# A change to a kernel

A Trainium2 kernel in raw Bass. Each change is traced through the code before it is run; then its result is given, and at the end why.

## The inputs

From the reference program:

~~~python
D_MODEL = 1024
BATCH = 1
SEQ = 1024
DEPTH = 1
DEC_BATCH = 8
DEC_SEQ = 1
PAST_LEN = 4096
PAGE_SIZE = 128
HEAD_DIM = 64
N_HEADS = D_MODEL // HEAD_DIM
MIX_WIDTH = N_HEADS * HEAD_DIM
NSA_HEADS = N_HEADS // 2
SB_HEADS = N_HEADS - NSA_HEADS
NSA_KV_HEADS = 2
NSA_GROUP = NSA_HEADS // NSA_KV_HEADS
CMP_BLOCK = 32
CMP_STRIDE = 16
CMP_HIDDEN = 2 * HEAD_DIM
SEL_BLOCK = 64
N_SEL = 16
N_LOCAL_FORCED = 2
WINDOW = 512
Q_BLOCK = 128
SEL_Q_BLOCK = 64
D_FF = ((8 * D_MODEL + 3 * 256 - 1) // (3 * 256)) * 256
ROPE_THETA = 10000.0
EPS = 1e-6
NEG = -1e30
Q_NSA_W = NSA_HEADS * HEAD_DIM
KV_NSA_W = 3 * 2 * NSA_KV_HEADS * HEAD_DIM
GATE_W = 3 * NSA_HEADS
SB_W = 3 * SB_HEADS * HEAD_DIM
OFF_KV = Q_NSA_W
OFF_GATE = OFF_KV + KV_NSA_W
OFF_SB = OFF_GATE + GATE_W
PROJ_W = OFF_SB + SB_W
kernel_name = 'hymba_nsa_stickbreaking_decode_step'
~~~

The reference program's inputs, by name, type and shape:

~~~text
x_prompt: float32 [1, 1024, 1024]
x_sample: float32 [8, 1, 1024]
cache_nsa_kv: float32 [1, 320, 128, 4, 2, 64]
cache_sb_kv: float32 [1, 320, 128, 2, 8, 64]
state_nsa_window: float32 [1, 8, 512, 2, 2, 64]
page_table: int32 [8, 32]
g_attn: float32 [1, 1024]
w_in: float32 [1, 1024, 2840]
g_q: float32 [1, 64]
g_k: float32 [1, 3, 64]
w_cmp1_k: float32 [1, 2048, 128]
w_cmp2_k: float32 [1, 128, 64]
pe_cmp_k: float32 [1, 32, 64]
w_cmp1_v: float32 [1, 2048, 128]
w_cmp2_v: float32 [1, 128, 64]
pe_cmp_v: float32 [1, 32, 64]
g_out_nsa: float32 [1, 8, 64]
g_out_sb: float32 [1, 8, 64]
w_out: float32 [1, 1024, 1024]
g_ffn: float32 [1, 1024]
w_gate_up: float32 [1, 1024, 5632]
w_down: float32 [1, 2816, 1024]
~~~

## The kernel

This version passes the check below. Parts that the changes do not touch are left out, as marked.

~~~python
import math
from contextlib import ExitStack
import numpy as np
import concourse.bass as bass
from concourse import mybir
F32 = mybir.dt.float32
F32R = mybir.dt.float32r
BF16 = mybir.dt.bfloat16
I32 = mybir.dt.int32
U32 = mybir.dt.uint32
ALU = mybir.AluOpType
ACT = mybir.ActivationFunctionType
AX = mybir.AxisListType
P = 128
D = 1024
SEQ = 1024
NB = 8
PAST = 4096
PAGE = 128
NPAGE = PAST // PAGE
# ... lines 21 to 27 left out
PROJ = 2840
KT = D // P
TILES = SEQ // P
NCP = (SEQ - 32) // 16 + 1
NCS = (PAST + 1 - 32) // 16 + 1
NBLK = PAST // 64
# ... lines 34 to 36 left out
SCALE = HD ** -0.5
COLS = [(0, 512), (512, 1024), (1024, 1304), (1304, 1816), (1816, 2328), (2328, 2840)]
GATE0, SBQ0, SBK0 = 1280, 1304, 1816
# ... lines 40 to 42 left out
def constants():
# ... lines 44 to 46 left out
    rot = np.stack([np.cos(ang), np.cos(ang), -np.sin(ang), np.sin(ang)], 1).astype(np.float32)
# ... lines 48 to 54 left out
    cmask = cmask.reshape(TILES, P, 64).transpose(1, 0, 2)
# ... lines 56 to 78 left out
    return {
        "c_rot": rot.reshape(TILES + 1, P, 128), "c_ident": np.eye(P, dtype=np.float32),
# ... lines 81 to 83 left out
def project(nc, io, g):
    with ExitStack() as ctx:
        sb = lambda n, s, t=F32: ctx.enter_context(nc.sbuf_tensor(n, s, t))
        ps = lambda n, s, t=F32: ctx.enter_context(nc.psum_tensor(n, s, t))
        sem = lambda n: g["sem"](n)
        KR, PR, NPG = 6, 4, NB * NPAGE
        g["z_s"] = io["h_s"][0:2 * P].rearrange("(p a) n -> p (a n)", p=P)
        w = sb("w_in_sb", [P, KT, PROJ])
        x = sb("x_sb", [P, 2, D])
        xT = sb("xT_sb", [P, 2, KT, P])
        pj = sb("proj_sb", [P, 2, PROJ])
        junk = sb("squares_sb", [P, D])
        ss = sb("ss_sb", [P, 2, 3])
        eps = sb("eps", [P, 1])
        graw = sb("gates_raw", [P, TILES + 1, 24])
        rot = sb("rot_sb", [P, TILES + 1, 2, HD])
        gat = sb("g_attn_col", [P, KT])
        gqk = sb("g_qk_sb", [P, 14, HD])
# ... lines 102 to 108 left out
        ts_hi = sb("turned_hi", [P, 14, P], F32R)
        ts_lo = sb("turned_lo", [P, 14, P], F32R)
        ts = sb("turned_sample", [P, 14, NB])
        zd = sb("z_all", [P, NB, NH, NPAGE])
# ... lines 113 to 118 stand in the diff
        pp = ps("pp", [P, 4, 512])
        pt = ps("pt", [P, 2, 512])
        w_loaded = [sem(f"w_loaded{c}") for c in range(6)]
        c_loaded, gat_loaded, table_loaded = sem("c_loaded"), sem("gat_loaded"), sem("table_loaded")
        x_loaded = [sem("x_loaded0"), sem("x_loaded1")]
        q_loaded = [sem("q_rows_loaded0"), sem("q_rows_loaded1")]
        k_loaded = [sem(f"key_page_loaded{r}") for r in range(KR)]
        x_rooted, x_rstd, x_turned, x_ready, eps_set = map(sem, ("x_rooted", "x_rstd", "x_turned", "x_ready", "eps_set"))
# ... lines 127 to 142 stand in the diff
                def load(n):
                    R, u = rows(n), n % 2
                    if n >= 2:
                        eng.wait_ge(x_rooted, n - 1)
                        eng.wait_ge(x_turned, 2 * (n - 1))
                    src = io["x_prompt"][0, (n - 1) * P:n * P, :] if n else io["x_sample"].rearrange("b t d -> (b t) d")
                    eng.dma_start(x[0:R, u, :], src).then_inc(x_loaded[u], 16)
                def key_page(m):
                    b, p = divmod(m, NPAGE)
                    if p == 0:
                        if b >= 2:
                            eng.wait_ge(multiplied, (b - 1) * NPAGE)
                        eng.dma_start(qb[:, b % 2], io["sbq_s"][b:b + 1, :].rearrange("o n -> (o n)").partition_broadcast(P)).then_inc(q_loaded[b % 2], 16)
                    if m >= KR:
# ... lines 157 to 187 stand in the diff
                eng.wait_ge(kv_stored, 32 * NTILE)
                eng.wait_ge(sb_stored, 16 * NTILE)
                eng.wait_ge(ts_stored, 32 * TILES)
                eng.wait_ge(sample_stored, 16)
            @block.gpsimd
            def _(eng):
                def multiply(m):
                    b, p = divmod(m, NPAGE)
                    if p == 0:
                        eng.wait_ge(q_loaded[b % 2], 16 * (b // 2) + 16)
                    eng.wait_ge(k_loaded[m % KR], 16 * (m // KR) + 16)
# ... lines 199 to 204 stand in the diff
            def _(eng):
                def square(n):
                    R, u = rows(n), n % 2
                    eng.wait_ge(x_loaded[u], 16 * (n // 2 + 1))
                    eng.drain()
                    eng.activation(junk[0:R, :], x[0:R, u, :], ACT.Square, accum_out=ss[0:R, u, 0:1])
                    if n == 0:
                        eng.wait_ge(eps_set, 1)
                    if n >= 2:
                        eng.wait_ge(x_rstd, n - 1)
                    eng.drain()
                    eng.activation(ss[0:R, u, 2:3], ss[0:R, u, 0:1], ACT.Sqrt, scale=1.0 / D, bias=eps[0:R, :]).then_inc(x_rooted, 1)
                def store_rows(n):
                    R, u, t0 = rows(n), n % 2, (n - 1) * P
                    k4 = kvo[0:R, 0:4, :].rearrange("p r e -> p (r e)")
                    k2 = kvo[0:R, 4:6, :].rearrange("p r e -> p (r e)")
                    eng.wait_ge(roped, n + 1)
                    if n >= 1:
                        eng.wait_ge(kv_stored, 32 * n)
                    rv = ro[0:R, 8:14, :].rearrange("p (r j) d -> p r (j d)", j=2)
                    kv = kvo[0:R, :, :].rearrange("p (r c) e -> p r c e", c=2)
                    pv = pj[0:R, u, 512:1280].rearrange("p (r c e) -> p r c e", r=3, c=2)
                    eng.activation(kv[:, :, 0, :], rv, ACT.Copy)
                    eng.activation(kv[:, :, 1, :], pv[:, :, 1, :], ACT.Copy).then_inc(kv_copied, 1)
# ... lines 229 to 235 stand in the diff
                    eng.wait_ge(turned_saved, 4 * n + 4)
                    if n == 0:
                        eng.dma_start(io["Ts"].rearrange("(m p) t -> p m t", p=P), ts[:, :, :], allow_slow_non_contiguous=True).then_inc(sample_stored, 16)
                        return
                    for name, part in (("T_hi", ts_hi), ("T_lo", ts_lo)):
                        eng.dma_start(io[name].rearrange("(m p) t -> p m t", p=P)[:, :, t0:t0 + P], part[:, :, :].bitcast(F32)).then_inc(ts_stored, 16)
                def round_turned(n, groups):
                    if n >= 2:
                        eng.wait_ge(ts_stored, 32 * (n - 1))
                    for b in groups:
                        eng.wait_ge(turned, 4 * n + b + 1)
                        for a, e, s in PARTS[b]:
# ... lines 248 to 276 stand in the diff
                    eng.activation(sq[0:R, 0:8, :].rearrange("p h d -> p (h d)"), pj[0:R, u, 0:512], ACT.Square)
# ... lines 278 to 287 stand in the diff
                eng.activation(g["gates"][0:NB, TILES, :], graw[0:NB, TILES, :], ACT.Sigmoid)
                store_turned(TILES)
            @block.tensor
            def _(eng):
                def x_transposes(n):
                    R, u = rows(n), n % 2
                    eng.wait_ge(x_loaded[u], 16 * (n // 2 + 1))
                    for b in range(2):
                        if n >= 1:
                            eng.wait_ge(x_ready, 2 * (n - 1) + b + 1)
                        for k in range(4):
                            mm = eng.transpose(px[:, b, k * P:k * P + R], x[0:R, u, (4 * b + k) * P:(4 * b + k + 1) * P], ident[0:R, 0:R])
                        mm.then_inc(x_turned, 1)
                def head_transposes(n, groups):
                    R, u = rows(n), n % 2
                    eng.wait_ge(roped, n + 1)
                    for b in groups:
                        m = 4 * n + b
                        if m >= 2:
                            eng.wait_ge(turned_saved, m - 1)
                        for k in range(4 * b, min(4 * b + 4, 14)):
                            if k < 4:
                                src = ro[0:R, 2 * k:2 * k + 2, :]
                            elif k < 6:
                                src = ro[0:R, 2 * k + 2:2 * k + 4, :]
                            else:
                                a = SBQ0 + (k - 6) * P
                                src = pj[0:R, u, a:a + P]
                            if k < 6:
# ... lines 317 to 342 stand in the diff
                def reduce(m):
                    b, p = divmod(m, NPAGE)
                    eng.wait_ge(multiplied, m + 1)
# ... lines 346 to 356 stand in the diff
                    eng.wait_ge(x_rooted, n + 1)
                    eng.reciprocal(ss[0:R, u, 1:2], ss[0:R, u, 2:3]).then_inc(x_rstd, 1)
                def rotate(n):
                    R, u = rows(n), n % 2
                    own = list(pages(n, 3))
                    eng.wait_ge(qk_squared, n + 1)
                    eng.tensor_reduce(hss[0:R, u, 0:14], sq[0:R, :, :], AX.X, ALU.add).then_inc(qk_summed, 1)
                    for m in own[0:2]:
# ... lines 365 to 371 stand in the diff
                    kk = pj[0:R, u, 512:1280].rearrange("p (r c j d) -> p r c j d", r=3, c=2, j=2)
                    eng.tensor_tensor(r1[0:R, 0:8, :], pj[0:R, u, 0:512].rearrange("p (h d) -> p h d", d=HD), rs[:, 0:8, :], ALU.mult)
                    eng.tensor_tensor(r1[0:R, 8:14, :].rearrange("p (r j) d -> p r j d", j=2), kk[:, :, 0, :, :], rs[:, 8:14, :].rearrange("p (r j) d -> p r j d", j=2), ALU.mult)
                    for m in own[2:4]:
                        reduce(m)
                    eng.drain()
                    if n == 0:
                        eng.wait_ge(c_loaded, 16 * 16)
                    eng.tensor_tensor(r1[0:R], r1[0:R], gqk[0:R], ALU.mult)
                    for m in own[4:6]:
                        reduce(m)
                    eng.drain()
                    cos, sin = (rot[0:R, n, i, :].unsqueeze(1).broadcast_to([R, 14, HD]) for i in range(2))
                    eng.tensor_tensor(ra[0:R], r1[0:R], cos, ALU.mult)
                    swapped = r1[0:R].rearrange("p h (s d) -> p h s d", s=2)[:, :, 1::-1, :]
                    eng.tensor_tensor(rb[0:R].rearrange("p h (s d) -> p h s d", s=2), swapped, sin.rearrange("p h (s d) -> p h s d", s=2), ALU.mult)
                    if n >= 1:
                        eng.wait_ge(turned, 4 * n)
                        eng.wait_ge(kv_copied, n)
                    for m in own[6:8]:
                        reduce(m)
                    eng.drain()
                    eng.tensor_tensor(ro[0:R], ra[0:R], rb[0:R], ALU.add).then_inc(roped, 1)
                def save_turned(n, groups):
                    R = rows(n)
                    if n >= 2:
                        eng.wait_ge(ts_stored, 32 * (n - 1))
                    for b in groups:
                        if n == 0:
                            eng.wait_ge(turned, b + 1)
                        else:
                            eng.wait_ge(rounded, 4 * (n - 1) + b + 1)
                        for a, e, s in PARTS[b]:
                            src = pt[:, b % 2, :].rearrange("p (k r) -> p k r", k=4)[:, a:e, 0:R]
                            out = slice(4 * b + a, 4 * b + e)
                            if n == 0:
                                ins = eng.tensor_scalar(ts[:, out, :], src, s, None, ALU.mult)
                                continue
                            ins = eng.scalar_tensor_tensor(ts_lo[:, out, :], src, s, ts_hi[:, out, :].bitcast(F32), ALU.mult, ALU.subtract)
# ... lines 411 to 431 stand in the diff
    hold = lambda n, s, t=F32: held.enter_context(nc.sbuf_tensor(n, s, t))
    g["kc"] = hold("kc_turned_d", [P, NB, NCS])
    g["vc"] = g["late"][:, 8192:10240].rearrange("p (c x d) -> p c x d", c=2, x=NB * KVH)
# ... lines 435 to 440 left out
    with ExitStack() as ctx:
        sb = lambda n, s, t=F32: ctx.enter_context(nc.sbuf_tensor(n, s, t))
        ps = lambda n, s, t=F32: ctx.enter_context(nc.psum_tensor(n, s, t))
        sem = lambda n: g["sem"](n)
        QUARTER, HALF, FIRST, BIAS = 8 * 256, 8, 127, 65
# ... lines 446 to 449 left out
        g.update({"masks": right("masks_b", [P, 3, P], BF16), "cmask": right("cmask_b", [P, TILES, 64], BF16),
# ... lines 451 to 461 left out
        px = ps("px_c", [P, 4, 512])
# ... lines 463 to 466 left out
        w_loaded = [sem("cmp_w_loaded_k"), sem("cmp_w_loaded_v")]
# ... lines 468 to 471 left out
        turned, hidden_done, gelu_done, block_done, keys_saved, values_saved = map(
            sem, ("rows_turned_s", "hidden_done", "gelu_done", "block_done", "keys_saved", "values_saved"))
        hi_saved, rest_saved, w_rounded, w_rest = map(sem, ("rows_hi_saved", "rows_rest_saved", "cmp_w_rounded", "cmp_w_rest"))
        pe_turned, cols_zeroed, pe_rounded, pe_rest, bias_saved = map(sem, ("pe_turned", "cols_zeroed", "pe_rounded", "pe_rest", "bias_saved"))
# ... lines 476 to 478 left out
        cmaskf = g["late"][:, 10624:11136].rearrange("p (t c) -> p t c", t=TILES)
        ready_for_decode, masks_loaded = sem("decode_tables_loaded"), sem("masks_loaded")
        def load_quarter(eng, who, b, h):
            for i in OWN[who]:
                page = eng.value_load(pt[0:1, bass.ds(b * NPAGE + 8 * h + i, 1)], min_val=0, max_val=NPOOL - 1)
                half = 64 * (i % 2)
                for r in range(2):
                    rows = io["cache_nsa"][bass.ds(page * 64, 64), r, 0:256].rearrange("s (v d) -> s v d", v=4)
                    eng.dma_start(pg[half:half + 64, h, i // 2, :, r, :], rows).then_inc(rows_loaded[who][h], 16)
        def load_pages(eng, who):
            def quarter(b, h):
                if not isinstance(b, int):
                    eng.wait_ge(turned, b * 16 + 4 * h - 8)
                elif h == 3:
# ... lines 493 to 501 left out
        width = lambda b, hf: BIAS + 1 if b is None else FIRST + 1
# ... lines 503 to 516 left out
        with nc.Block() as block:
# ... lines 518 to 526 left out
            def _(eng):
                for kk, s in enumerate("kv"):
                    eng.dma_start(pe[:, kk, :], io[f"pe_cmp_{s}"][0].rearrange("(m r) d -> m (r d)", r=2)).then_inc(pe_loaded, 16)
                for k in range(4):
                    for r in range(2):
                        rows = io["nsa_p"][2 * P * k:2 * P * (k + 1), 0:256].rearrange("(p r) (v d) -> r p v d", r=2, v=4)[r]
                        eng.dma_start(pg[:, 3, k, :, r, :], rows).then_inc(prompt_loaded, 16)
                eng.dma_start(pt[:, :], io["page_table"].rearrange("b (o n) -> o (b n)", o=1)).then_inc(table_ready, 16)
                for kk, s in enumerate("kv"):
                    eng.dma_start(w1[:, kk], io[f"w_cmp1_{s}"][0].rearrange("(a j p) n -> p a j n", a=2, p=P)).then_inc(w_loaded[kk], 16)
                for kk, s in enumerate("kv"):
# ... lines 538 to 545 left out
                for name, src in (("ovl", io["c_ov"]), ("selc", io["c_sel"]), ("ranks", io["c_ranks"]), ("blk", io["c_blk"]), ("pageof", io["c_pageof"]),
                                  ("own", io["c_own"]), ("pti", io["page_table"].rearrange("b n -> n b")), ("wn", io["win_new"])):
                    eng.dma_start(d[name][...], src, allow_slow_non_contiguous=True).then_inc(ready_for_decode, 16)
# ... lines 549 to 554 left out
            def _(eng):
# ... lines 556 to 559 left out
                def turn_tile(b, hf, t):
# ... lines 561 to 569 left out
                    for v in range(4):
                        src = pg[:, h, j, v, :, :].rearrange("p r d -> p (r d)")
                        mm = eng.transpose(px[:, t % 4, v * P:(v + 1) * P], src, ident[:, :])
# ... lines 573 to 629 left out
            def place(xt, b, hf, t):
                at = 16 * t + (hf if b is not None else 0)
                return xt[:, slot(b, hf), :, :, at:at + 16]
            turned_tile = lambda t: px[:, t % 4, :].rearrange("p (v c j) -> p v j c", v=4, j=8)
# ... lines 634 to 637 left out
            def _(eng):
# ... lines 639 to 641 left out
                zero(xt_hi[:, 1, :, :, FIRST + 1:FIRST + 2], 1)
                zero(xt_lo[:, 1, :, :, FIRST + 1:FIRST + 2], 1).then_inc(cols_zeroed, 1)
# ... lines 644 to 648 left out
                for kk in range(2):
                    ins = eng.tensor_tensor(pe_place(xt_lo, kk), pe_col(kk), pe_place(xt_hi, kk).bitcast(F32), ALU.subtract)
                ins.then_inc(pe_rest, 1)
# ... lines 652 to 654 left out
                def rest_of_tile(b, hf, t):
# ... lines 656 to 659 left out
                    if border:
                        eng.tensor_copy(xt_lo[:, 0, :, :, 0:1], xt_lo[:, 1, :, :, FIRST:FIRST + 1])
# ... lines 662 to 671 left out
                def save_values(b):
                    eng.wait_ge(block_done, 2 if b is None else b * 2 + 4)
                    if b is None:
                        src = pv[0:NCP, 0:256].rearrange("p (v c d) -> p v c d", v=2, c=2)[:, :, 0, :]
                        eng.tensor_copy(vcp[0:NCP, :, 0:HD], src).then_inc(values_saved, 1)
# ... lines 677 to 700 left out
            def _(eng):
                def round_w(i):
                    if i % 2 == 0:
                        eng.wait_ge(w_loaded[i // 2], 16)
                    eng.activation(w1_hi[:, i // 2, i % 2], w1[:, i // 2, i % 2], ACT.Copy).then_inc(w_rounded, 1)
                def round_tile(b, hf, t):
# ... lines 707 to 710 left out
                    if b is not None and t == 0:
                        if not (isinstance(b, int) and b == 0 and hf == 0):
                            eng.wait_ge(hidden_done, b * 4 + 2 * hf)
                        if border:
                            eng.activation(xt_hi[:, 0, :, :, 0:1], xt_hi[:, 1, :, :, FIRST:FIRST + 1].bitcast(F32), ACT.Copy)
                    eng.activation(place(xt_hi, b, hf, t), turned_tile(t), ACT.Copy).then_inc(hi_saved, 1)
                def gelu(b, hf, kk):
                    eng.wait_ge(hidden_done, kk + 1 if b is None else b * 4 + 2 * hf + kk + 3)
                    if b is None:
                        eng.wait_ge(bias_saved, kk + 1)
                        n, at, all_ = NCP, 0, NCP
                    else:
                        n, at, all_ = FIRST + hf, FIRST * hf, NCS
                        if hf == 0:
                            eng.wait_ge(block_done, b * 2 + 1 + kk)
                    src = ph[:, kk, 0:2 * width(b, hf)].rearrange("p (v c) -> p v c", v=2)[:, :, 0:n]
                    out = hid[:, kk, 0:2 * all_].rearrange("p (v c) -> p v c", v=2)[:, :, at:at + n]
                    eng.activation(out, src, ACT.Gelu_apprx_tanh, bias=peb[:, kk:kk + 1]).then_inc(gelu_done, 1)
# ... lines 729 to 737 left out
                def first():
# ... lines 739 to 743 left out
                    for kk in range(2):
                        ins = eng.activation(pe_place(xt_hi, kk), pe_col(kk), ACT.Copy)
                    ins.then_inc(pe_rounded, 1)
# ... lines 747 to 753 left out
def attend_prompt(nc, io, g):
    with ExitStack() as ctx:
        sb = lambda n, s, t=F32: ctx.enter_context(nc.sbuf_tensor(n, s, t))
        ps = lambda n, s, t=F32: ctx.enter_context(nc.psum_tensor(n, s, t))
        sem = g["sem"]
# ... lines 759 to 771 left out
        S = ps("scores", [P, 2, 1024])
        PT = ps("turned_ps", [P, 2, 512])
# ... lines 774 to 792 left out
        vx_loaded, dec_loaded, ones_set, pool_steps = map(sem, ("vx_loaded", "dec_consts_loaded", "ones_set", "pool_steps"))
# ... lines 794 to 798 left out
        qk_done, max_done, z_copied, log_done, relu_done, scan_done, logw_ready, exp_done, stick_done, turned, pv_done, out_done, steps = map(sem, names)
# ... lines 800 to 803 left out
        logged, sp_done, cum_done, logw_done, weights_done, v_used, masked, row_done, row_saved, row_stored = map(sem, names)
# ... lines 805 to 835 left out
        with nc.Block() as block:
# ... lines 837 to 895 left out
            def _(eng):
# ... lines 897 to 918 left out
                    edges = [((tiles - 1) * P, 1 if kind == "sb" else 0)]
# ... lines 920 to 933 left out
                def transposes(N, m):
                    u, t, kind, lo, tiles = BACK[m % U]
                    f = front_of(m)
                    src = prs if kind == "sb" else pr[:, f % 2]
# ... lines 938 to 950 left out
                def product(N, kv, m):
                    u, t, kind, lo, tiles = BACK[m % U]
                    base = (m // U) * G
                    for b in range(G0[m % U], G0[m % U + 1]):
                        eng.wait_ge(saved[b % 2], N * (G // 2) + (base + b) // 2 + 1)
                    if m % 4 == 0 and not (zero(N) and m == 0):
                        eng.wait_ge(out_done, N * (U // 4) + m // 4)
                    if zero(N) and m == 1:
                        eng.wait_ge(vx_loaded, 64)
                        eng.wait_ge(ones_set, 1)
                    if m % H == 3:
                        eng.wait_ge(values_loaded[u], (N if m >= 0 else N - 1) * 16 + 16)
                    for c in range(tiles):
                        if kind == "cmp":
                            l, r = prT[:, m % 2, 0, :], vcp[:, bass.ds(kv, 1), :].rearrange("p o d -> p (o d)")
                        elif kind == "sb":
                            l, r = prT[:, m % 2, c, :], vs[:, u, c, :]
                        else:
                            l, r = prT[:, m % 2, c, :], vx[:, 0 if kind == "sel" else 1, lo + c, bass.ds(kv, 1), :].rearrange("p o d -> p (o d)")
                        mm = eng.matmul(O[:, OUT[kind]:OUT[kind] + r.shape[-1]], l, r, start=c == 0, stop=c == tiles - 1)
                    mm.then_inc(pv_done, 1)
# ... lines 972 to 1012 left out
            def save_groups(eng, N, m, e):
                tiles = BACK[m % U][4]
                base, first = (m // U) * G, G0[m % U]
                for b in range(first, G0[m % U + 1]):
# ... lines 1017 to 1024 left out
                    src = PT[:, b % 2, 0:k * P].rearrange("p (c q) -> p c q", q=P)
                    if e == 0:
                        eng.tensor_copy(out, src).then_inc(saved[0], 1)
                    else:
                        eng.activation(out, src, ACT.Copy).then_inc(saved[1], 1)
            @block.scalar
            def _(eng):
# ... lines 1032 to 1065 left out
                def save_row(h):
                    eng.wait_ge(row_done, h + 1)
                    eng.wait_ge(row_stored, h * 16 + 16)
                    eng.activation(orow[:, :], DB[0:1, :], ACT.Copy).then_inc(row_saved, 1)
# ... lines 1070 to 1102 left out
            def _(eng):
# ... lines 1104 to 1119 left out
                def scan(N, s):
# ... lines 1121 to 1126 left out
                    eng.tensor_tensor_scan(rev(dd), rev(lg), rev(rl), 0.0, ALU.add, ALU.add).then_inc(scan_done, 1)
# ... lines 1128 to 1142 left out
                        eng.tensor_copy(mix[:, t:t + 4, bass.ds(h * HD + 512, HD)], raw[:, t:t + 4, OUT["sb"]:NOUT])
# ... lines 1144 to 1200 left out
def attend_new(nc, io, g):
    with ExitStack() as ctx:
        sb = lambda n, s, t=F32: ctx.enter_context(nc.sbuf_tensor(n, s, t))
        sem = lambda n: g["sem"](n)
        X, ROWS, NG = NB * KVH, 64, NSEL - 2
        HB, HALF = NB // 2, 32
# ... lines 1207 to 1224 left out
        R, Q1, Q2 = (late[:, a:a + 512].rearrange("p (x j) -> p x j", j=NBLK) for a in (10240, 10752, 2560))
# ... lines 1226 to 1235 left out
        ps = ctx.enter_context(nc.psum_tensor("dec_ps", [P, 8, 512], F32))
# ... lines 1237 to 1239 left out
        SC, PT, RB, ID = ps[0:ROWS, 0], ps[:, 1], ps[:, 2], ps[:, 3]
# ... lines 1241 to 1246 left out
        (q_spread, pt_set, cmp_scored, cmp_max, cmp_exped, cmp_probs, cmp_turned, cmp_saved, outer_done, base_done,
         rows_done, oh_done, ids_done, ids_set, k_turned, k_saved, new_turned, new_saved, win_scored, win_max, win_exped,
         win_turned, win_saved, sel_scored, sel_max, sel_exped, sel_turned, sel_saved, o_done, o_read, o_ready, o_stored, outs_stored) = map(sem, names)
# ... lines 1250 to 1256 left out
        def forced(eng, b):
            for half, n in ((0, 0), (1, NPAGE - 1)):
                page = eng.value_load(pt[0:1, b * NPAGE + n:b * NPAGE + n + 1], min_val=0, max_val=NPOOL - 1)
                src = cache[bass.ds(page, 1), 64 * half:64 * half + 64, 256:512].rearrange("o s e -> (o s) e")
                eng.dma_start(kv[64 * half:64 * half + 64, b, 0, :], src).then_inc(forced_loaded[b], 16)
        def gather(eng, e, bs):
# ... lines 1263 to 1265 left out
            for i, (b, j, z) in enumerate(todo):
# ... lines 1267 to 1269 left out
                src = io["cache_blocks"][bass.ds(here, 1)].rearrange("o s u d -> (o s) u d")[:, 4 + j:8:2, :]
                h, c = 64 * (z % 2), 1 + z // 2
                dst = kv[h:h + 64, b, c, :].rearrange("p (u j d) -> p u j d", u=2, j=2)[:, :, j, :]
                eng.dma_start(dst, src).then_inc(sel_loaded[b][e], 16)
        with nc.Block() as block:
            @block.sync
            def _(eng):
# ... lines 1277 to 1287 left out
                for i, (dst, src) in enumerate(((out_rows(0), o[:, 0, :]), (out_rows(2), o[:, 1, :]),
                                                (out_rows(1)[0:HALF], o_sel[:, 0, :]), (out_rows(1)[HALF:ROWS], o_sel[:, 1, :]))):
                    eng.wait_ge(o_ready, i + 1)
                    eng.dma_start(dst, src).then_inc(o_stored, 16)
# ... lines 1292 to 1434 left out
            def _(eng):
# ... lines 1436 to 1444 left out
                for j in range(KVH):
                    for b in range(NB):
                        ins = eng.tensor_copy(qb[64 * j:64 * j + 64, b, 8 * b + 4 * j:8 * b + 4 * j + 4], qT[64 * j:64 * j + 64, :, b])
# ... lines 1448 to 1467 left out
                for c in range(2):
                    ins = eng.tensor_tensor(outer[:, c], pS[:, c, :].unsqueeze(2).broadcast_to([P, X, NBLK]), ovl[:, c, :].unsqueeze(1).broadcast_to([P, X, NBLK]), ALU.mult)
# ... lines 1470 to 1494 left out
                def save_out(i, denominator):
# ... lines 1496 to 1498 left out
                    ins = eng.tensor_reduce(o[:, i, :], om.rearrange("p x d -> p d x"), AX.X, ALU.add)
                    if denominator is not None:
                        eng.reciprocal(st[:, denominator, 2:3], st[:, denominator, 1:2])
                        eng.drain()
                        ins = eng.tensor_scalar(o[:, i, :], o[:, i, :], st[:, denominator, 2:3], None, ALU.mult)
# ... lines 1504 to 1555 left out
def mix_out(nc, io, g):
    with ExitStack() as ctx:
        sb = lambda n, s, t=F32: ctx.enter_context(nc.sbuf_tensor(n, s, t))
        ps = lambda n, s, t=F32: ctx.enter_context(nc.psum_tensor(n, s, t))
        sem = lambda n: g["sem"](n)
        NTILE = TILES + 1
        rows = lambda n: P if n < TILES else NB
# ... lines 1563 to 1567 left out
        RAW = 2
# ... lines 1569 to 1577 left out
        ss = sb("h_ss", [P, 2, 3])
# ... lines 1579 to 1583 left out
        px = ps("px2", [P, 2, 512])
        py = ps("py2", [P, 2, 512])
        ph = ps("ph2", [P, 2, 2, 512])
        gout_loaded, gffn_loaded, dec_loaded, eps_set = map(sem, ("g_out_loaded", "g_ffn_loaded", "dec_loaded", "eps_set2"))
        w_loaded = [sem(f"w_out_loaded{r}") for r in range(RAW)]
# ... lines 1589 to 1593 left out
        mix_ready, squared, summed, rooted16, normed, turned, mT_saved, projected, h_done, h_rooted, h_normed, h_turned, h_saved = map(sem, names)
# ... lines 1595 to 1602 left out
                def load_w(k):
                    if k >= RAW:
                        eng.wait_ge(w_rest, k - RAW + 1)
                    eng.dma_start(raw[:, k % RAW], wv[:, k]).then_inc(w_loaded[k % RAW], 16)
# ... lines 1607 to 1797 left out
def swiglu(nc, io, g):
    NF, NC, CW, KH = DFF // P, 3, TOK // 3, KT // 2
    NTILE = TILES + 1
    rows = lambda n: P if n < TILES else NB
    with ExitStack() as ctx:
        sb = lambda n, s, t=F32: ctx.enter_context(nc.sbuf_tensor(n, s, t))
# ... lines 1804 to 1806 left out
        QW = D // 4
        wd_raw = late[:, 0:2 * NF * QW].rearrange("p (u f n) -> p u f n", u=2, f=NF)
        wd_loaded = [g["sem"](f"wd_loaded{q}") for q in range(4)]
        wdv = io["w_down"][0].rearrange("(f p) (q n) -> q p f n", p=P, q=4)
        with ExitStack() as c2:
            sem = lambda n: g["sem"](n)
# ... lines 1813 to 1819 left out
            pg = c2.enter_context(nc.psum_tensor("pg", [P, 2, NC, 512], F32))
# ... lines 1821 to 1916 left out
        with ExitStack() as c2:
            sem = lambda n: g["sem"](n)
            py = c2.enter_context(nc.psum_tensor("py3", [P, 4, 512], F32))
            HF = NF // 2
# ... lines 1921 to 1924 left out
            hr = c2.enter_context(nc.sbuf_tensor("h_back", [P, 4, QW], F32))
# ... lines 1926 to 1931 left out
            CG = 4
# ... lines 1933 to 2031 left out
def build(nc, io):
    with ExitStack() as ctx:
        sb = lambda n, s, t=F32: ctx.enter_context(nc.sbuf_tensor(n, s, t))
        taken = []
        def new_sem(name):
            taken.append(nc.alloc_semaphore(name))
# ... lines 2038 to 2043 left out
        g = {"sem": new_sem, "ident": sb("ident", [P, P]), "gates": sb("gates", [P, TILES + 1, 24])}
# ... lines 2045 to 2071 left out
    arrays, io = {}, {}
# ... lines 2073 to 2077 left out
        io[name] = nc.dram_tensor("in_" + name, a.shape, mybir.dt.from_np(a.dtype), kind="ExternalInput").ap()
    for name, a in constants().items():
        arrays[name] = np.ascontiguousarray(a)
        io[name] = nc.dram_tensor(name, a.shape, F32, kind="ExternalInput").ap()
# ... lines 2082 to 2084 left out
        io[n] = flat(outs[n])
# ... lines 2086 to 2093 left out
        io[part] = scratch(part, (NT * HD, SEQ))
# ... lines 2095 to 2109 left out
~~~

## The check

Each version is built for the chip and then run in the instruction-level simulator with its race detector on. The run must end, and the outputs must be finite and agree with the reference within bounds. A version can fail by a data race, a semaphore race, a deadlock, NaN or inf, wrong values, a read of memory that it has not written, or a refusal by the build. The simulator fills memory that was never written with NaN and refuses most reads of bytes that still belong to an earlier tile.

## Change 1, to the kernel above

~~~diff
--- before.py
+++ after.py
@@ -113,6 +113,7 @@
         kr = sb("key_pages", [P, KR, 512])
         prod = sb("key_products", [P, PR, 512])
         qb = sb("sb_q_rows", [P, 2, 512])
+        xTs = sb("x_sample_turned", [P, KT, NB])
         sbq = qb[0:NB, 1, :]
         table = sb("page_row", [1, NPG], I32)
         px = ps("px", [P, 2, 512])
@@ -127,16 +128,18 @@
         proj_done, proj_saved = map(sem, ("proj_done", "proj_saved"))
         qk_squared, qk_summed, qk_rooted, roped, kv_copied = map(sem, ("qk_squared", "qk_summed", "qk_rooted", "roped", "kv_copied"))
         turned, turned_saved, sbq_scaled, sbq_stored = map(sem, ("turned", "turned_saved", "sbq_scaled", "sbq_stored"))
-        multiplied, reduced, rounded = map(sem, ("keys_multiplied", "keys_reduced", "turned_rounded"))
+        multiplied, reduced, rounded, summed = map(sem, ("keys_multiplied", "keys_reduced", "turned_rounded", "sample_summed"))
         PARTS = ([(0, 4, SCALE)], [(0, 2, 1.0), (2, 4, SCALE)], [(0, 2, SCALE), (2, 4, 1.0)], [(0, 2, 1.0)])
         kv_stored, sb_stored, ts_stored, sample_stored, z_stored = map(sem, ("kv_stored", "sb_stored", "ts_stored", "sample_stored", "z_stored"))
         NTILE = TILES + 1
         COLS = [(SBQ0, SBK0), (0, 512), (512, 1024), (1024, 1304), (1816, 2328), (2328, 2840)]
         rows = lambda n: P if n else NB
         ident = g["ident"]
-        PAGES = [(0, 0, 0, 8)] + [(8, 7, 8, 8)] * TILES
-        FIRST = [[sum(map(sum, PAGES[:n])) + sum(PAGES[n][:k]) for k in range(5)] for n in range(NTILE)]
+        PAGES = [(4, 6, 6, 8, 2), (0, 4, 4, 8, 0), (0, 0, 0, 8, 6)] + [(6, 6, 6, 8, 6)] * (TILES - 3)
+        PAGES.append((8, 7, 8, 8, NPG - sum(map(sum, PAGES)) - 31))
+        FIRST = [[sum(map(sum, PAGES[:n])) + sum(PAGES[n][:k]) for k in range(6)] for n in range(NTILE)]
         pages = lambda n, k: range(FIRST[n][k], FIRST[n][k + 1])
+        at = lambda n, c: 2 * c + n if n < 2 else 6 * n + c
         with nc.Block() as block:
             @block.sync
             def _(eng):
@@ -157,31 +160,26 @@
                         eng.wait_ge(multiplied, m - KR + 1)
                     page = eng.value_load(table[0:1, m:m + 1], min_val=0, max_val=NPOOL - 1)
                     eng.dma_start(kr[:, m % KR], io["cache_sb"][bass.ds(page * P, P), 0, :]).then_inc(k_loaded[m % KR], 16)
+                def load_w(c):
+                    a, b = COLS[c]
+                    eng.dma_start(w[:, :, a:b], wv[:, :, a:b]).then_inc(w_loaded[c], 16)
                 load(0)
                 eng.dma_start(gat[:, :], io["g_attn"].rearrange("a (k p) -> p (a k)", p=P), allow_slow_non_contiguous=True).then_inc(gat_loaded, 16)
                 wv = io["w_in"][0].rearrange("(k p) n -> p k n", p=P)
-                for c, (a, b) in enumerate(COLS):
-                    eng.dma_start(w[:, :, a:b], wv[:, :, a:b]).then_inc(w_loaded[c], 16)
-                    if c == 2:
-                        load(1)
+                load_w(0)
+                load(1)
                 eng.dma_start(table[:, :], io["page_table"].rearrange("b (o n) -> o (b n)", o=1)).then_inc(table_loaded, 16)
-                for h in range(8):
-                    eng.dma_start(gqk[:, h, :], io["g_q"][0].partition_broadcast(P)).then_inc(c_loaded, 16)
-                for r in range(3):
-                    for j in range(2):
-                        eng.dma_start(gqk[:, 8 + 2 * r + j, :], io["g_k"][0, r].partition_broadcast(P)).then_inc(c_loaded, 16)
-                eng.dma_start(rot[:, 0], io["c_rot"][TILES].rearrange("p (a e) -> p a e", a=2)).then_inc(c_loaded, 16)
-                eng.dma_start(rot[:, 1:NTILE], io["c_rot"][0:TILES].rearrange("n p (a e) -> p n a e", a=2)).then_inc(c_loaded, 16)
+                load_w(1)
+                load_w(2)
                 eng.wait_ge(table_loaded, 16)
                 eng.wait_ge(sbq_stored, 16)
-                for n in range(NTILE):
-                    for m in pages(n, 0):
-                        key_page(m)
-                    if n + 2 < NTILE:
-                        load(n + 2)
-                    for k in (1, 2, 3):
-                        for m in pages(n, k):
-                            key_page(m)
+                for m in range(NPG):
+                    key_page(m)
+                    if m in (2, 5, 8):
+                        load_w(m // 3 + 3)
+                    for n in range(2, NTILE):
+                        if m == (10 if n == 2 else FIRST[n - 1][1]):
+                            load(n)
                 eng.wait_ge(reduced, NPG)
                 eng.dma_start(g["z_s"], zd[:, :, :, :].rearrange("p b h n -> p (b h n)")).then_inc(z_stored, 16)
                 eng.wait_ge(z_stored, 16)
@@ -199,6 +197,13 @@
                     if m >= PR:
                         eng.wait_ge(reduced, m - PR + 1)
                     eng.tensor_tensor(prod[:, m % PR], kr[:, m % KR], qb[:, b % 2], ALU.mult).then_inc(multiplied, 1)
+                for h in range(8):
+                    eng.dma_start(gqk[:, h, :], io["g_q"][0].partition_broadcast(P)).then_inc(c_loaded, 16)
+                for r in range(3):
+                    for j in range(2):
+                        eng.dma_start(gqk[:, 8 + 2 * r + j, :], io["g_k"][0, r].partition_broadcast(P)).then_inc(c_loaded, 16)
+                eng.dma_start(rot[:, 0], io["c_rot"][TILES].rearrange("p (a e) -> p a e", a=2)).then_inc(c_loaded, 16)
+                eng.dma_start(rot[:, 1:NTILE], io["c_rot"][0:TILES].rearrange("n p (a e) -> p n a e", a=2)).then_inc(c_loaded, 16)
                 for m in range(NPG):
                     multiply(m)
             @block.scalar
@@ -229,7 +234,7 @@
                     eng.wait_ge(kv_copied, n + 1)
                     eng.dma_start(io["nsa_p"][t0:t0 + R, :] if n else io["nsa_s"], k4).then_inc(kv_stored, 16)
                     eng.dma_start(io["win_p"][t0:t0 + R, :] if n else io["win_new"], k2).then_inc(kv_stored, 16)
-                    eng.wait_ge(proj_saved, 6 * n + 6)
+                    eng.wait_ge(proj_saved, at(n, 5) + 1)
                     eng.dma_start(io["sb_p"][t0:t0 + R, :] if n else io["sb_s"], pj[0:R, u, SBK0:PROJ]).then_inc(sb_stored, 16)
                 def store_turned(n):
                     t0 = (n - 1) * P
@@ -248,29 +253,28 @@
                             src = pt[:, b % 2, :].rearrange("p (k r) -> p k r", k=4)[:, a:e, :]
                             ins = eng.activation(ts_hi[:, 4 * b + a:4 * b + e, :], src, ACT.Copy, scale=s)
                         ins.then_inc(rounded, 1)
-                square(0)
-                for n in range(NTILE):
-                    R, u = rows(n), n % 2
-                    if n + 1 < NTILE:
-                        square(n + 1)
-                    for c, (a, b) in enumerate(COLS):
-                        if n >= 2 and c == 0:
+                def save(n, c):
+                    R, u, (a, b) = rows(n), n % 2, COLS[c]
+                    if c == 0:
+                        if n >= 2:
                             eng.wait_ge(sb_stored, 16 * (n - 1))
                             eng.wait_ge(turned, 4 * (n - 1))
                             eng.wait_ge(roped, n - 1)
-                        if c == 0:
-                            eng.wait_ge(x_rstd, n + 1)
-                        eng.wait_ge(proj_done, 6 * n + c + 1)
-                        eng.activation(pj[0:R, u, a:b], pp[0:R, (6 * n + c) % 4, 0:b - a], ACT.Copy, scale=ss[0:R, u, 1:2]).then_inc(proj_saved, 1)
-                        if n == 0 and c == 0:
-                            eng.drain()
-                            eng.activation(sbq, pj[0:R, u, SBQ0:SBK0], ACT.Copy, scale=SCALE).then_inc(sbq_scaled, 1)
-                            eng.wait_ge(sbq_scaled, 1)
-                            eng.dma_start(io["sbq_s"], sbq).then_inc(sbq_stored, 16)
-                        if n >= 2 and c in (3, 4):
-                            round_turned(n - 1, (0, 1) if c == 3 else (2, 3))
-                        if n >= 1 and c == 3:
-                            store_rows(n - 1)
+                        eng.wait_ge(x_rstd, n + 1)
+                    if n == 0:
+                        eng.wait_ge(summed, c + 1)
+                        src = pj[0:R, u, a:b]
+                    else:
+                        eng.wait_ge(proj_done, at(n, c) + 1)
+                        src = pp[0:R, at(n, c) % 4, 0:b - a]
+                    eng.activation(pj[0:R, u, a:b], src, ACT.Copy, scale=ss[0:R, u, 1:2]).then_inc(proj_saved, 1)
+                    if n == 0 and c == 0:
+                        eng.drain()
+                        eng.activation(sbq, pj[0:R, u, SBQ0:SBK0], ACT.Copy, scale=SCALE).then_inc(sbq_scaled, 1)
+                        eng.wait_ge(sbq_scaled, 1)
+                        eng.dma_start(io["sbq_s"], sbq).then_inc(sbq_stored, 16)
+                def square_heads(n):
+                    R, u = rows(n), n % 2
                     eng.drain()
                     if n >= 1:
                         eng.wait_ge(roped, n)
@@ -278,10 +282,46 @@
                     kk = pj[0:R, u, 512:1280].rearrange("p (r c e) -> p r c e", r=3, c=2)[:, :, 0, :]
                     eng.activation(sq[0:R, 8:14, :].rearrange("p (r j) d -> p r (j d)", j=2), kk, ACT.Square).then_inc(qk_squared, 1)
                     eng.activation(graw[0:R, (n - 1) % NTILE, :], pj[0:R, u, GATE0:GATE0 + 24], ACT.Copy)
+                def root_heads(n):
+                    R, u = rows(n), n % 2
                     eng.wait_ge(qk_summed, n + 1)
                     eng.activation(hss[0:R, u, 0:14], hss[0:R, u, 0:14], ACT.Sqrt, scale=1.0 / HD, bias=eps[0:R, :]).then_inc(qk_rooted, 1)
-                    if n >= 1:
-                        store_turned(n - 1)
+                square(0)
+                save(0, 0)
+                square(1)
+                save(1, 0)
+                for c in range(1, 6):
+                    save(0, c)
+                    save(1, c)
+                    if c == 3:
+                        square_heads(0)
+                        root_heads(0)
+                square(2)
+                square_heads(1)
+                root_heads(1)
+                for n in range(2, NTILE):
+                    if n + 1 < NTILE:
+                        square(n + 1)
+                    for c in range(6):
+                        save(n, c)
+                        if n == 2:
+                            if c == 0:
+                                store_rows(0)
+                                store_turned(0)
+                            if c in (2, 3):
+                                round_turned(1, (0, 1) if c == 2 else (2, 3))
+                            if c == 4:
+                                store_rows(1)
+                        else:
+                            if c in (1, 2):
+                                round_turned(n - 1, (0, 1) if c == 1 else (2, 3))
+                            if c == 4:
+                                store_rows(n - 1)
+                        if c == 3:
+                            square_heads(n)
+                            root_heads(n)
+                        if c == 5:
+                            store_turned(n - 1)
                 round_turned(TILES, range(4))
                 store_rows(TILES)
                 eng.activation(g["gates"][:, 0:TILES, :], graw[:, 0:TILES, :], ACT.Sigmoid)
@@ -317,26 +357,41 @@
                                 src = src.rearrange("p h d -> p (h d)")
                             mm = eng.transpose(pt[:, m % 2, (k % 4) * P:(k % 4) * P + R], src, ident[0:R, 0:R])
                         mm.then_inc(turned, 1)
-                for n in range(NTILE):
-                    R, u = rows(n), n % 2
-                    x_transposes(n) if n == 0 else None
-                    for c, (a, b) in enumerate(COLS):
-                        m = 6 * n + c
-                        if c == 0:
-                            eng.wait_ge(x_ready, 2 * n + 2)
+                def product(n, c):
+                    R, u, (a, b), m = rows(n), n % 2, COLS[c], at(n, c)
+                    if c == 0:
+                        eng.wait_ge(x_ready, 2 * n + 2)
+                    if n == 0:
+                        eng.wait_ge(w_loaded[c], 16)
+                    if m >= 4:
+                        eng.wait_ge(proj_saved, m - 3)
+                    for k in range(KT):
+                        if n == 0:
+                            r0 = 32 * (k % 4)
+                            mm = eng.matmul(pp[r0:r0 + NB, m % 4, 0:b - a], xTs[:, k, :], w[:, k, a:b], start=k < 4, stop=k >= 4)
+                        else:
+                            mm = eng.matmul(pp[0:R, m % 4, 0:b - a], xT[:, u, k, 0:R], w[:, k, a:b], start=(k == 0), stop=(k == KT - 1))
+                    mm.then_inc(proj_done, 1)
+                x_transposes(0)
+                for c in range(6):
+                    product(0, c)
+                    if c == 0:
+                        x_transposes(1)
+                    if c == 5:
+                        x_transposes(2)
+                    product(1, c)
+                for n in range(2, NTILE):
+                    for c in range(6):
+                        if n == 2:
+                            if c == 0:
+                                head_transposes(0, range(4))
+                            if c in (2, 3):
+                                head_transposes(1, (0, 1) if c == 2 else (2, 3))
+                        elif c in (1, 2):
+                            head_transposes(n - 1, (0, 1) if c == 1 else (2, 3))
                         if c == 4 and n + 1 < NTILE:
                             x_transposes(n + 1)
-                        if c == 4 and n >= 1:
-                            head_transposes(n - 1, (0, 1))
-                        if c == 5 and n >= 1:
-                            head_transposes(n - 1, (2, 3))
-                        if n == 0:
-                            eng.wait_ge(w_loaded[c], 16)
-                        if m >= 4:
-                            eng.wait_ge(proj_saved, m - 3)
-                        for k in range(KT):
-                            mm = eng.matmul(pp[0:R, m % 4, 0:b - a], xT[:, u, k, 0:R], w[:, k, a:b], start=(k == 0), stop=(k == KT - 1))
-                        mm.then_inc(proj_done, 1)
+                        product(n, c)
                 head_transposes(TILES, range(4))
             @block.vector
             def _(eng):
@@ -346,11 +401,12 @@
                     eng.tensor_reduce(zd[:, b, :, NPAGE - 1 - p], prod[:, m % PR].rearrange("p (h d) -> p h d", h=NH), AX.X, ALU.add).then_inc(reduced, 1)
                 def save_xT(n):
                     R, u = rows(n), n % 2
-                    if n >= 2:
+                    if n >= 3:
                         eng.wait_ge(proj_done, 6 * (n - 1))
                     for b in range(2):
                         eng.wait_ge(x_turned, 2 * n + b + 1)
-                        eng.tensor_tensor(xT[:, u, 4 * b:4 * b + 4, 0:R], px[:, b, :].rearrange("p (k r) -> p k r", k=4)[:, :, 0:R],
+                        out = xT[:, u, 4 * b:4 * b + 4, :] if n else xTs[:, 4 * b:4 * b + 4, :]
+                        eng.tensor_tensor(out, px[:, b, :].rearrange("p (k r) -> p k r", k=4)[:, :, 0:R],
                                           gat[:, 4 * b:4 * b + 4].to_broadcast([P, 4, R]), ALU.mult).then_inc(x_ready, 1)
                 def row_rstd(n):
                     R, u = rows(n), n % 2
@@ -365,7 +421,7 @@
                         reduce(m)
                     eng.wait_ge(qk_rooted, n + 1)
                     eng.reciprocal(hss[0:R, u, 0:14], hss[0:R, u, 0:14])
-                    if n + 1 < NTILE:
+                    if 1 <= n < TILES:
                         row_rstd(n + 1)
                     eng.drain()
                     rs = hss[0:R, u, 0:14].to_broadcast([R, 14, HD])
@@ -411,21 +467,53 @@
                         ins.then_inc(turned_saved, 1)
                 eng.memset(eps[:, :], EPS).then_inc(eps_set, 1)
                 eng.wait_ge(gat_loaded, 16)
+                def reduce_all(n, k):
+                    for m in pages(n, k):
+                        reduce(m)
+                def sum_sample(c):
+                    (a, b), bank = COLS[c], at(0, c) % 4
+                    out = pj[0:NB, 0, a:b]
+                    eng.wait_ge(proj_done, at(0, c) + 1)
+                    eng.tensor_copy(out, pp[0:NB, bank, 0:b - a])
+                    for r in range(1, 4):
+                        eng.drain()
+                        ins = eng.tensor_tensor(out, pp[32 * r:32 * r + NB, bank, 0:b - a], out, ALU.add)
+                    ins.then_inc(summed, 1)
                 save_xT(0)
                 row_rstd(0)
-                for n in range(NTILE):
-                    for k in (0, 1):
-                        for m in pages(n, k):
-                            reduce(m)
+                sum_sample(0)
+                save_xT(1)
+                row_rstd(1)
+                sum_sample(1)
+                reduce_all(0, 0)
+                sum_sample(2)
+                reduce_all(0, 1)
+                sum_sample(3)
+                reduce_all(0, 2)
+                sum_sample(4)
+                rotate(0)
+                sum_sample(5)
+                save_xT(2)
+                reduce_all(0, 4)
+                save_turned(0, range(4))
+                rotate(1)
+                save_turned(1, (0, 1))
+                reduce_all(1, 1)
+                save_turned(1, (2, 3))
+                reduce_all(1, 2)
+                save_xT(3)
+                rotate(2)
+                reduce_all(2, 4)
+                for n in range(3, NTILE):
+                    reduce_all(n, 0)
+                    save_turned(n - 1, (0, 1))
+                    reduce_all(n, 1)
+                    save_turned(n - 1, (2, 3))
+                    reduce_all(n, 2)
                     if n + 1 < NTILE:
                         save_xT(n + 1)
-                    if n >= 1:
-                        save_turned(n - 1, (0, 1))
-                    for m in pages(n, 2):
-                        reduce(m)
-                    if n >= 1:
-                        save_turned(n - 1, (2, 3))
                     rotate(n)
+                    reduce_all(n, 4)
                 save_turned(TILES, range(4))
 def compress(nc, io, g):
     held = g["held"] = ExitStack()
~~~

### Trace

Step 1. The hunks in order, without judgement.
- Hunk 1 adds `xTs`, [P, 8, 8] fp32, 256 bytes per partition.
- Hunk 2 adds semaphore `summed`, a five-part `PAGES`, a six-entry `FIRST`, and `at(n, c)`, which interleaves tiles 0 and 1 in the `pp` banks.
- Hunk 3 (sync) adds `load_w`; weights 3 to 5 load after pages 2, 5 and 8, and x tiles load at given pages.
- Hunk 4 (gpsimd) takes over the 16 `c_loaded` DMAs ahead of the multiplies.
- Hunks 5 and 6 (scalar) rename the `proj_saved` wait and split the tile loop into `save`, `square_heads` and `root_heads`.
- Hunk 7 (tensor) adds `product`, which writes the sample tile in four 32-partition quadrants, and a new order of transposes.
- Hunks 8 to 10 (vector) send `save_xT` for n = 0 to `xTs`, limit `row_rstd`, add `sum_sample`, and set a hand-written order of `reduce_all`, `rotate` and `save_turned`.

Step 2. Page counts. NPG = 8 * 32 = 256. The first three tuples sum to 4+6+6+8+2 = 26, 0+4+4+8+0 = 16 and 0+0+0+8+6 = 14; five tuples of 32 give 160; together 216. The appended tuple ends in 256 - 216 - 31 = 9. There are nine tuples for NTILE = 9, and the total is 256. The counts cover every page once.

Step 3. `load_w(m // 3 + 3)` for m = 2, 5, 8 gives 3, 4, 5, so each weight loads once; `wv` is bound before the first call. `load(2)` comes at page 10, `load(3)` at FIRST[2][1] = 42, `load(4)` at 56 + 6 = 62, and `load(8)` at 190. The `c_loaded` DMAs number 8 + 6 + 2 = 16, matching `eng.wait_ge(c_loaded, 16 * 16)`.

Step 4. Quadrant products. For n = 0, k = 0..3 start in rows 0, 32, 64, 96 and k = 4..7 add to the same rows. Can one start clear another's bits? The Trainium skill's PSUM page says that a first matmul clears its bank only in the quadrants it writes, and that groups in different quadrants of one bank are independent. The four sums survive. `sum_sample` takes one PSUM input and one SBUF input per instruction, with a drain between adds; only one operand is in PSUM, so the one-PSUM-input limit holds. Rows 0..7 of each quadrant are exactly those written.

Step 5. Bank order for tiles 0 and 1. at(0, c) = 0, 2, .., 10 and at(1, c) = 1, 3, .., 11, and both tensor and scalar use that order. A product at index m waits `proj_saved` >= m - 3. For m = 4 that is the save of index 0; for m = 11 it is index 7. Vector reads of a sample bank precede its scalar save through `eng.wait_ge(summed, c + 1)`, so bank reuse is ordered. From n = 2, at = 6n + c starts at 12, continuing without a gap.

Step 6. Does tensor read the sample's key columns only after scalar has scaled them? `head_transposes(0, range(4))` is issued before `product(2, 0)`. Its last `proj_saved` wait was `product(1, 5)`, at value 8, while `save(0, 4)`, which scales columns 1816 to 2328 in place, makes the value 9. The other waits are `roped` >= 1 and, for b = 2, `turned_saved` >= 1. `rotate(0)` depends on `qk_rooted` >= 1, which precedes `save(0, 4)` on scalar. `save_turned(0)` has no `rounded` wait for n = 0. The printed lines give no edge from that save to the b = 2 transposes, though the save would normally finish much earlier. This is a possible race; for n >= 1 `save_turned` waits `rounded`, which closes it there.

Step 7. The early startup dependencies. Vector runs `sum_sample(3)` before pages 10..15. That needs weight 3, issued after page 2, and page 2 needs nothing reduced. `sum_sample(5)` needs weight 5, issued after page 8; `key_page(8)` needs `multiplied` >= 3, which needs no reduction. `product(0, 5)` is issued before `x_transposes(2)`, so `sum_sample(5)` can finish before `save_xT(2)`. No cycle so far.

Step 8. The page order on vector. The ring rules are `eng.wait_ge(multiplied, m + 1)` in `reduce` and `eng.wait_ge(reduced, m - PR + 1)` in `multiply`, with PR = 4, and gpsimd multiplies in order 0..255. Vector therefore has to reduce in nearly the same order. By hand:
- `reduce_all(0, 0)`: pages 0..3
- `reduce_all(0, 1)`: 4..9
- `reduce_all(0, 2)`: 10..15
- `rotate(0)`: `pages(0, 3)`, 16..23
- `reduce_all(0, 4)`: 24, 25
Now `reduced` = 26.

Step 9. The next calls are `save_turned(0, range(4))`, then `rotate(1)`, and only afterwards `reduce_all(1, 1)` and `reduce_all(1, 2)`. What does `rotate(1)` own? FIRST[1] = 26, 26, 30, 34, 42, 42. So `pages(1, 3)` is 34..41, while `pages(1, 1)` is 26..29 and `pages(1, 2)` is 30..33. `rotate(1)` reduces 34 first, after its `tensor_reduce` of the head squares, through `for m in own[0:2]`.

Step 10. Can `reduce(34)` start? It waits `multiplied` >= 35, so page 34 must be multiplied. Gpsimd with `reduced` = 26 may do page 29 (needs 26) but page 30 needs 27. `multiplied` stops at 30. The only instructions that raise `reduced` are vector's reduces, and vector sits in `rotate(1)`, ahead of `reduce_all(1, 1)`. Vector waits for gpsimd at 35, gpsimd waits for vector at 27, and neither has other work that could release the other. The loads do not help: `key_page(36)` waits `multiplied` >= 31, so sync stops as well.

Step 11. Does vector really arrive there? `rotate(1)` first waits `qk_squared` >= 2. Scalar does `save(0, 5)`, `save(1, 5)`, `square(2)`, `square_heads(1)`; `square(2)` needs x tile 2, loaded at page 10, and `x_rstd` >= 1; `square_heads(1)` needs `roped` >= 1 from `rotate(0)`. `save_turned(0)` gets `turned` 1..4 from tensor, and each save releases the next transpose. All are met, so vector reaches `reduce(34)`.

Step 12. Remaining places. Tile 2 owns 42..55 as `rotate(2)` 42..49 and `reduce_all(2, 4)` 50..55, in order; from n = 3 the loop takes k = 0, 1, 2, 3, 4 in order. Only tile 1's parts are out of order, because parts 1 and 2 are reduced after part 3. `save_xT(3)` waits `proj_done` >= 12, which covers tile 1's last product, index 11.

Step 13. Weighing. The circular wait between `reduce(34)` and `multiply(30)` holds on every schedule and rests on printed lines. The unordered read of step 6 comes slightly earlier in program order but is only possible, and its report depends on how the detector credits the waits. The forecast is a hang in `project`, with vector waiting for `multiplied` 35 and gpsimd waiting for `reduced` 27.

Verdict before the run: it deadlocks (chance of passing: 3 in 100).

### Result

The version failed with a data race.

~~~text
RaceCondition: Single-core race (core 0)
READ(proj_sb) without proper synchronization with prior op WRITE(proj_sb) which is Activation instruction #19, but this READ is only synchronized with Activation instructions through #18.
Prior Instruction I-5301 : ACT Activation wait:S[sample_summed]>=5 out=[dt.float32@proj_sb_set+1816:[[5680, 8], [1, 512]]] in=[dt.float32@proj_sb_set+1816:[[5680, 8], [1, 512]], 0, dt.float32@ss_sb_set+1:[[6, 8], [1, 1]], 0] func=ActivationFunctionType.Copy  update:S[proj_saved]++1
Current Instruction I-5876 :  PE Matmult out=[dt.float32@pt_set+256:[[1024, 128], [1, 8]]] in=[dt.float32@ident_set:[[128, 8], [1, 8]], dt.float32@proj_sb_set+1816:[[5680, 8], [1, 128]]] start_tensor_calc=True stop_tensor_calc=True is_transpose=True tile_size=(32, 128) tile_position=(0, 0) 
~~~

## Trying a fix

Step 6 found this: the PE read from column 1816 is the b = 2 transpose k = 10, and Activation #19 is `save(0, 4)`, while PE knows only #18. `proj_saved` must reach `at(n, 4) + 1`. Separately, page order (steps 8 to 10) and `store_rows(0)`'s place deadlock.

~~~diff
--- before.py
+++ after.py
@@ -300,4 +300,5 @@
                 square_heads(1)
                 root_heads(1)
+                store_rows(0)
                 for n in range(2, NTILE):
                     if n + 1 < NTILE:
@@ -307,5 +308,4 @@
                         if n == 2:
                             if c == 0:
-                                store_rows(0)
                                 store_turned(0)
                             if c in (2, 3):
@@ -342,4 +342,5 @@
                     R, u = rows(n), n % 2
                     eng.wait_ge(roped, n + 1)
+                    eng.wait_ge(proj_saved, at(n, 4) + 1)
                     for b in groups:
                         m = 4 * n + b
@@ -497,9 +498,9 @@
                 reduce_all(0, 4)
                 save_turned(0, range(4))
+                reduce_all(1, 1)
+                reduce_all(1, 2)
                 rotate(1)
                 save_turned(1, (0, 1))
-                reduce_all(1, 1)
                 save_turned(1, (2, 3))
-                reduce_all(1, 2)
                 save_xT(3)
                 rotate(2)
~~~

For tile 0 the new wait is 9, raised by `save(0, 4)` without needing these transposes. Pages 26 to 41 now reduce in order, ending the circular wait. `store_rows(0)` now precedes `save(2, 0)`, which waits for its `sb_stored`, and `square(3)`, whose load needs `rotate(1)` to pass `kv_copied`. No semaphore total or memory size changes. The remaining risk is an ordering fault in left-out lines or later phases; a pass is likelier. Chance of passing: 77 in 100.

The patched version passed the check.

The run confirms the combined patch in the simulator (the patched version was not run on a chip); no hunk ran alone. It cures the race, though in tile 0, and in tiles 2 to 8, the `b` = 0 and 1 transposes now also wait for `save(n, 4)`, whose columns they do not read; the wait could stand inside the loop for `b` = 2 alone. Pages 26 to 29 no longer stand between the two `save_turned(1, ..)` calls, and pages 30 to 33 no longer follow the second. "whose load needs `rotate(1)` to pass `kv_copied`" is false: `load(3)` needs `reduced` 33, reached before `rotate(1)`.

## Why change 1 failed

The message gives the rule: a read needs a synchronization edge to the prior write. Before the change the head squares followed all six saves, so `roped` implied them, and in pass n of its loop, which turned tile n - 1, PE's earlier products had already waited for at least 6n. The change moved `square_heads(0)` to `c == 3`, ahead of `save(0, 4)`, and PE's products had waited only for 8 where 9 is needed. The Trainium skill's big-picture page calls unsynchronized access to the same memory a real hazard, so a chip could transpose unscaled keys.

The trace in hindsight. Step 6 found the reported pair, with the right values, and wrote "The printed lines give no edge". Step 13 then ranked it as "only possible". Step 6 had leaned on usual timing ("would normally finish much earlier"), and step 13 left the report to "how the detector credits the waits"; the message shows that a missing edge is enough. Step 13 itself placed the read earlier in program order, and PE meets it without needing `reduce(34)`.

The cycle of steps 8 to 10 recounts correctly, though the failing run stopped at the race and did not show it. The patched version has it no more: 26..33 are reduced before `rotate(1)` takes 34..41.

Step 1 misnumbers the hunks from the seventh on: the diff has eleven, of which 5 to 7 are scalar's, 8 is tensor's and 9 to 11 are vector's.

No step visited scalar's `eng.wait_ge(sb_stored, 16 * (n - 1))` in `save(2, 0)`. Among the printed lines only `store_rows` raises `sb_stored`, and its first call stood after that save: a further hang by the code, which no run showed.

To carry over. When a producer's signal is moved ahead of some of the writes it used to follow, check for each reader whether the waits it has passed, directly or through another engine, still cover those writes. A missing edge under a race detector counts as a failure even when timing would normally hide it.
